# A change to a kernel

A Trainium2 kernel in raw Bass. Each change is traced through the code before it is run; then its result is given, and at the end why.

## The inputs

From the reference program:

~~~python
D_MODEL = 1024
BATCH = 1
SEQ = 256
DEPTH = 2
GRID_W = 64
CTX_LEN = 256
N_MIXERS = 4
Q_BLOCK = 128
ROPE_BASE = 10000.0
EPS = 1e-6
ADA_CHUNKS = 6
RET_HEADS = 4
RET_DK = D_MODEL // RET_HEADS
RET_DV = 2 * RET_DK
RET_CHUNK = 128
DIFF_HEADS = 8
DIFF_DH = D_MODEL // (2 * DIFF_HEADS)
DIFF_DV = 2 * DIFF_DH
NA_HEADS = 16
NA_DH = D_MODEL // NA_HEADS
NA_WIN_H = 8
NA_WIN_W = 16
MLA_HEADS = 16
MLA_Q_RANK = 256
MLA_KV_RANK = 128
MLA_NOPE = 64
MLA_ROPE = 32
MLA_V = 64
MLA_QK = MLA_NOPE + MLA_ROPE
FFN_HIDDEN = -(-8 * D_MODEL // (3 * 256)) * 256
N_MIXERS_2 = 2
D_FF = 4 * D_MODEL
CONV_WIDTH = 31
CONV_DIM = D_MODEL
MLSTM_INNER = 2 * D_MODEL
MLSTM_HEADS = 4
MLSTM_HEAD_DIM = MLSTM_INNER // MLSTM_HEADS
QKV_CONV_WIDTH = 5
CHUNK = 128
N_A = (DEPTH + 1) // 2
N_B = DEPTH // 2
ALPHA = (2 * DEPTH) ** 0.25
BETA = (8 * DEPTH) ** -0.25
LN_EPS = 1e-5
_drawn_inputs = setup_inputs
def setup_inputs(seed=0):
    out = dict(first_inputs(seed))
    for name, value in second_inputs(seed + 1).items():
        if name != "x":
            out[name + "_2"] = value
    return out
def setup_inputs(seed=0):
    import zlib
    import numpy as np
    out = dict(_drawn_inputs(seed))
    spreads = {}
    factors = {'ret_norm_g': 8.0,
     'diff_q_norm_g': 8.0,
     'diff_k_norm_g': 8.0,
     'diff_lambda': 8.0,
     'diff_subln_g': 24.052,
     'ada_b_2': 2.995,
     'conv_b_pw1_2': 8.0,
     'conv_b_dw_2': 8.0,
     'conv_ln_g_2': 35.719,
     'conv_ln_b_2': 41.824,
     'conv_b_pw2_2': 22.635,
     'ml_b_conv_2': 8.0,
     'ml_b_o_2': 26.115,
     'ml_gn_g_2': 28.546,
     'ml_skip_2': 28.586}
    for name, (base, spread) in spreads.items():
        noise = np.random.default_rng([zlib.crc32(name.encode()), seed]).standard_normal(out[name].shape)
        drawn = base * np.exp(spread * noise) if base else spread * noise
        out[name] = __import__('jax').numpy.asarray(drawn.astype(out[name].dtype))
    for name, factor in factors.items():
        out[name] = (out[name] * factor).astype(out[name].dtype)
    return out
~~~

## The kernel

This version passes the check below. Parts that the changes do not touch are left out, as marked.

~~~python
import math
from contextlib import ExitStack
import numpy as np
import concourse.bass as bass
from concourse import mybir
P = 128
D = 1024
LAT = 256
CTX = 256
TOK = LAT + CTX
DC = D // P
GRID_W = 64
RET_HEADS, RET_DK, RET_DV = 4, 256, 512
DIFF_HEADS, DIFF_DH, DIFF_DV = 8, 64, 128
FFN = 2816
FFN_C = FFN // P
MLP_HALF_C = 16
CONV_W, CONV_ROWS = 31, LAT // GRID_W
# ... lines 19 to 21 left out
CONV_OUT = CONV_IN - 2 * CONV_PAD
CONV_CTX = CONV_ROWS * ROW_PADDED
ML_INNER, ML_HEADS, ML_DH, ML_TAPS = 2048, 4, 512, 5
MLC = ML_INNER // P
ML_IN = LAT + CTX + 2 * (ML_TAPS - 1)
ML_OUT = ML_IN - (ML_TAPS - 1)
ML_CTX = LAT + ML_TAPS - 1
# ... lines 29 to 31 left out
ADA_TILES = 48
PHASES = [("ret_qk", 16), ("ret_v", 16), ("ret_g", 16), ("ret_out", 16), ("ffn0_in", 44), ("ffn0_out", 22),
          ("diff_qk", 16), ("diff_v", 8), ("diff_out", 8), ("ffn1_in", 44), ("ffn1_out", 22),
          ("pw1", 16), ("pw2", 8),
          ("mlp0a_in", 16), ("mlp0a_out", 16), ("mlp0b_in", 16), ("mlp0b_out", 16),
          ("up_x", 16), ("up_z", 16), ("ml_v", 32), ("ml_o", 64), ("ml_q", 32), ("ml_k", 32), ("down", 16),
          ("mlp1a_in", 16), ("mlp1a_out", 16), ("mlp1b_in", 16), ("mlp1b_out", 16)]
FIRST = {}
_n = 0
for _name, _count in PHASES:
    FIRST[_name] = _n
    _n += _count
N_TILES = _n
# ... lines 45 to 52 stand in the diff
_n = 0
for _name, _count in VEC_LAYOUT:
# ... lines 55 to 61 stand in the diff
    ACT = mybir.ActivationFunctionType
    ALU = mybir.AluOpType
    AX = mybir.AxisListType
    MUL, ADD, SUB, MAX, MIN = ALU.mult, ALU.add, ALU.subtract, ALU.max, ALU.min
    ctx = ExitStack()
    with ctx:
        base = (nc.sbuf_base + 31) // 32 * 32
        def at(name, shape, offset, dt=F32):
            return nc.alloc_sbuf_tensor_at(name, shape, dt, offset=base + offset)
        K = 1024
        RAW = at("w_raw", [P, SLOTS, 1024], 0)
# ... lines 73 to 75 left out
        H_AT, ARENA, TMP_AT, CONST_AT = 64 * K, 96 * K, 192 * K, 202 * K
        HHI = at("h_hi", [P, DC, TOK], H_AT, F32R)
        HLO = at("h_lo", [P, DC, TOK], H_AT + 16 * K, F32R)
        TMP = at("tmp", [P, 2560], TMP_AT)
        IDENT = at("ident", [P, P], CONST_AT)
        ONES = at("ones", [P, P], CONST_AT + 512)
# ... lines 82 to 87 stand in the diff
        ROPE = at("ret_rope", [P, 2, 2, LAT], ARENA + 64 * K)
        DECAY_E = at("ret_dist", [P, 6, 512], H_AT)
# ... lines 90 to 92 left out
        RSTAT = at("ret_stat", [P, 32], H_AT + 30 * K)
        LG = at("log_gamma", [P, 8], H_AT + 30 * K + 256)
        YHI = at("ret_y_hi", [P, 16, TOK], ARENA, F32R)
# ... lines 96 to 101 stand in the diff
        DO = at("diff_o", [P, 8, LAT], ARENA + 40 * K)
# ... lines 103 to 115 left out
        DCOL = at("diff_col", [P, 64], ARENA + 88 * K)
        CIN = at("conv_in", [P, 8, CONV_IN], ARENA)
        CACC = at("conv_acc", [P, 2, CONV_OUT], ARENA + 24 * K)
# ... lines 119 to 121 left out
        XMHI = at("xm_hi", [P, MLC, TOK], ARENA, F32R)
        XMLO = at("xm_lo", [P, MLC, TOK], ARENA + 32 * K, F32R)
# ... lines 124 to 126 left out
        MOG = at("ml_o_grp", [P, 2, 2, 1024], ARENA + 80 * K)
# ... lines 128 to 133 stand in the diff
        ROWS = at("ml_rows", [4, 16, 512], ARENA + 32 * K)
# ... lines 135 to 137 left out
        MO2 = at("ml_o2", [P, 2, 4096], H_AT)
# ... lines 139 to 145 stand in the diff
        GN_STATS, GN_AGGR = TMP[:, COLS_AT + 64:COLS_AT + 112], TMP[:, COLS_AT + 112:COLS_AT + 128]
        GN_VAR, GN_RSTD = TMP[:, COLS_AT + 128:COLS_AT + 136], TMP[:, COLS_AT + 136:COLS_AT + 144]
        GN_NMR = TMP[:, COLS_AT + 144:COLS_AT + 152]
# ... lines 149 to 154 stand in the diff
        def S(name):
            if name not in sems:
# ... lines 157 to 163 stand in the diff
            a = layer * 2 * ADA_TILES + (chunk * DC + c) * 2 + stream
# ... lines 165 to 167 left out
            return STREAMS[:T // LAT]
# ... lines 169 to 175 stand in the diff
                with eng.Fori(0, n) as i:
                    for s in range(body):
                        f(i * body + s, i, s)
            else:
                for s in range(n * body):
                    f(s, 0, s)
            for s in range(total - n * body):
                f(n * body + s, n, s)
        class Chain:
            def __init__(self, eng, sem):
                self.eng, self.sem, self.at = eng, sem, 0
            def __call__(self, ins):
                self.at = self.at + 1
                ins.then_inc(self.sem, 1)
                self.eng.wait_ge(self.sem, self.at)
# ... lines 191 to 212 stand in the diff
        @block.gpsimd
        def _(pool):
            pool.dma_start(VECS[:, :], vecs_d).then_inc(S("vecs_in"), 16)
            pool.dma_start(X[:, :, :], x_t).then_inc(S("x_in"), 16)
# ... lines 217 to 225 left out
            pool.wait_ge(S("tile_done"), FIRST["ret_g"] + COUNT["ret_g"])
# ... lines 227 to 229 left out
            pool.wait_ge(S("tile_done"), FIRST["ffn0_out"] + COUNT["ffn0_out"])
# ... lines 231 to 239 left out
            pool.wait_ge(S("tile_done"), FIRST["ffn1_out"] + COUNT["ffn1_out"])
# ... lines 241 to 251 left out
            for g in range(4):
                pool.wait_ge(S("o_done"), 4 * (g + 1))
                pool.dma_start(o_spill[:, :, 1024 * g:1024 * (g + 1)], MOG[:, g % 2, :, :])\
                    .then_inc(S(f"o_spilled{g % 2}"), 16)
# ... lines 256 to 269 stand in the diff
            mm = nc.tensor.matmul
# ... lines 271 to 289 left out
                    last.then_inc(S("tile_done"), 1)
                tiles(pe, COUNT[ph], body, tile)
            def gemm_cols(ph, T, hi, lo, ready, ready_base):
                g0, n = FIRST[ph], COUNT[ph]
                for k in range(n):
                    slot = (g0 + k) % SLOTS
                    pe.wait_ge(S("w_lo_done"), g0 + k + 1)
                    pe.wait_ge(S(ready), ready_base + k + 1)
                    for o in range(DC):
                        last = split_mm(PS[o][:, 0:T], w(slot, o * P, P), (hi[:, k, 0:T], lo[:, k, 0:T]),
                                        k == 0, k == n - 1)
                        if k == n - 1 and o < DC - 1:
                            last.then_inc(S("bank_done"), 1)
                    last.then_inc(S("tile_done"), 1)
# ... lines 304 to 317 left out
                    last.then_inc(S("tile_done"), 1)
# ... lines 319 to 323 left out
            def feature_sums(z, T, ready, ready_base, bank):
                for c in range(DC):
# ... lines 326 to 345 stand in the diff
# ... lines 346 to 387 left out
            def ffn(layer, T, q, m, xbase, in_free):
# ... lines 389 to 391 left out
# ... lines 392 to 398 stand in the diff
            pe.wait_ge(S("var_done"), 3)
            pe.wait_ge(S("diff_tab_in"), 32)
            g0 = FIRST["diff_qk"]
# ... lines 402 to 413 left out
                    last.then_inc(S("tile_done"), 1)
# ... lines 415 to 535 left out
                    last.then_inc(S("tile_done"), 1)
# ... lines 537 to 558 left out
            for d in range(2):
                for j in range(6):
                    row = ROWS[0:4, 12 + d, j * P:(j + 1) * P] if j < 4 else \
                        ROWS[0:4, 14 + d, (j - 4) * P:(j - 3) * P]
# ... lines 563 to 569 stand in the diff
                    if n >= 2:
                        pe.wait_ge(S("rb_copy"), n - 1)
                    mm(PS[5 + n % 2][:, 0:LAT], ROWS[0:4, 10, h * P:(h + 1) * P], ROWS[0:4, 14 + d, LAT:2 * LAT],
# ... lines 573 to 579 stand in the diff
# ... lines 580 to 612 left out
        def _(act):
            def f(out, in_, func, **kw):
                return nc.scalar.activation(out, in_, func, **kw)
# ... lines 616 to 619 left out
                    act.wait_ge(S("tile_done"), n - LOOKAHEAD)
                f(WHI[:, slot, :], RAW[:, slot, :], ACT.Copy).then_inc(S("w_hi_done"), 1)
            def hi_ahead(ph, t, s):
                n0 = FIRST[ph] + LOOKAHEAD
                hi(t + n0, (n0 + s) % SLOTS, first=isinstance(t, int) and t + n0 < SLOTS)
            def weights_only(ph):
                tiles(act, COUNT[ph], SLOTS, lambda t, i, s: hi_ahead(ph, t, s))
# ... lines 627 to 634 left out
            def h_hi(m, T):
                for c in range(DC):
                    act.wait_ge(S("raw_done"), m * DC + c + 1)
                    f(HHI[:, c, 0:T], tmp(c % 2, T), ACT.Copy).then_inc(S("h_hi_done"), 1)
            def log_sigmoid(q, a, e, u, l):
                act.wait_ge(S("ls_abs"), q + 1)
                f(e, a, ACT.Exp, scale=-1.0).then_inc(S("ls_exp"), 1)
# ... lines 642 to 648 stand in the diff
# ... lines 649 to 660 left out
                act.wait_ge(S("tile_done"), t + (FIRST["ret_g"] + 1))
# ... lines 662 to 683 left out
            for c in range(16):
                f(YHI[:, c, :], RG[:, c, :], ACT.Copy).then_inc(S("ret_y_hi_done"), 1)
            weights_only("ret_out")
            def ffn(layer, T, q, m, x0):
# ... lines 688 to 693 stand in the diff
                    if s % 2 == 0:
                        act.wait_ge(S("tile_done"), t + (FIRST[ph] + 1))
                        act.wait_ge(S(f"ffn{layer}_g_free"), p + 3)
# ... lines 697 to 703 stand in the diff
# ... lines 704 to 757 left out
                    act.wait_ge(S("tile_done"), FIRST["pw1"] + t + 1)
# ... lines 759 to 783 left out
                        act.wait_ge(S("tile_done"), t + (FIRST[ph] + 1))
# ... lines 785 to 795 left out
                act.wait_ge(S("tile_done"), t + (FIRST["up_x"] + 1))
# ... lines 797 to 800 left out
                act.wait_ge(S("tile_done"), t + (FIRST["up_z"] + 1))
# ... lines 802 to 804 left out
            for c in range(MLC):
                act.wait_ge(S("vt_tr"), c + 1)
# ... lines 807 to 827 stand in the diff
            for n in range(8):
                act.wait_ge(S("rb_mm"), n + 1)
                f(X[:, n, LAT:TOK], PS[5 + n % 2][:, 0:LAT], ACT.Copy).then_inc(S("rb_copy"), 1)
# ... lines 831 to 854 left out
        def _(dve):
# ... lines 856 to 858 left out
            def lo(n, slot):
                dve.wait_ge(S("w_hi_done"), n + 1)
                V.tensor_tensor(WLO[:, slot, :], RAW[:, slot, :], WHI[:, slot, :].bitcast(F32), SUB)\
                    .then_inc(S("w_lo_done"), 1)
# ... lines 863 to 870 stand in the diff
                    dve.wait_ge(S("bank_done"), banks[0])
                else:
                    dve.wait_ge(S("tile_done"), FIRST[ph] + tiles_in)
# ... lines 874 to 914 left out
            def log_sigmoid(q, x, a, e, u, l, t1, out):
# ... lines 916 to 924 left out
# ... lines 925 to 947 stand in the diff
            dve.wait_ge(S("rope_in"), 16)
            rot = tmp(4, LAT)
            for t in range(16):
                lo_ahead("ret_qk", t, t)
                dve.wait_ge(S("tile_done"), FIRST["ret_qk"] + t + 1)
# ... lines 953 to 957 left out
# ... lines 958 to 970 stand in the diff
                V.tensor_scalar(RG[:, t, :], RG[:, t, :], VECS[:, bass.ds(t + VEC["ret_norm_g"], 1)], None, MUL)\
# ... lines 972 to 977 left out
            for h in range(RET_HEADS):
# ... lines 979 to 1004 left out
                for t in range(4):
                    dve.wait_ge(S("on_t_done"), 4 * h + t + 1)
                    y = RG[:, 4 * h:4 * h + 4, t * P:(t + 1) * P]
                    V.tensor_tensor(y, PS[7][:, :].rearrange("p (f n) -> p f n", f=4), y, MUL)\
                        .then_inc(S("ret_y_done"), 1)
            dve.wait_ge(S("ret_y_done"), 16)
            for c in range(16):
# ... lines 1012 to 1025 stand in the diff
                        dve.wait_ge(S("tile_done"), t + (FIRST[ph] + 1))
# ... lines 1027 to 1038 stand in the diff
            modulate(2, TOK, 1, 0, True)
            dve.wait_ge(S("diff_tab_in"), 32)
            for t in range(16 + 3):
# ... lines 1042 to 1044 left out
                    dve.wait_ge(S("tile_done"), FIRST["diff_qk"] + t + 1)
# ... lines 1046 to 1066 left out
                if 0 <= u < 16:
                    dst = DK[:, u, 0:LAT] if u < 8 else DQ[:, u - 8, :]
                    dve.wait_ge(S("dqk_rot"), u + 1)
                    V.tensor_tensor(DRT[:, :], PS[6 + u % 2][:, 0:LAT], D_SIN, MUL)
# ... lines 1071 to 1078 stand in the diff
            own(V.tensor_tensor(DLAM[:, 0:64], DLAM[:, 0:64], DLAM[:, 64:128], MUL))
# ... lines 1080 to 1113 left out
                    V.tensor_copy(DO[:, h, :], PS[6 + h % 2][:, 0:LAT]).then_inc(S("d_ocopy"), 1)
            for h in range(DIFF_HEADS + 1):
# ... lines 1116 to 1122 left out
                if 0 <= g:
                    dve.wait_ge(S("do_std"), g + 1)
# ... lines 1125 to 1131 stand in the diff
            modulate(4, TOK, 2, 0, False, alpha=TOK)
# ... lines 1133 to 1138 left out
                dve.wait_ge(S("tile_done"), FIRST["pw1"] + t + 1)
# ... lines 1140 to 1181 left out
            def mlp(j, T, q, m, ln, x0):
                layer = 2 + j
                norm_x(ln, q, T, "ln1_g", "ln1_b", j)
                modulate(m, T, layer, 3, False, alpha=T)
                for n, half in enumerate("ab"):
# ... lines 1187 to 1192 stand in the diff
                        dve.wait_ge(S("m_sq_done"), t + (done + 1))
# ... lines 1194 to 1201 stand in the diff
# ... lines 1202 to 1215 left out
            GT = tmp(4)[0:16, :]
            def gate_add(n, mms):
                dve.wait_ge(S("gate_mm"), mms)
                if n == 0:
                    ins = V.tensor_scalar(GT, PS[0][0:16, :], vec("b_gate")[0:16, :], None, ADD)
                else:
                    ins = V.tensor_tensor(GT, PS[0][0:16, :], GT, ADD)
                ins.then_inc(S("gate_acc"), 1)
# ... lines 1224 to 1232 stand in the diff
                    bank_ready("ml_o", n, 4, 16 * (g + 1))
# ... lines 1234 to 1263 stand in the diff
                    bank_ready("ml_q", o, 8, MLC * (grp + 1))
# ... lines 1265 to 1271 stand in the diff
# ... lines 1272 to 1309 left out
            for h in range(ML_HEADS):
# ... lines 1311 to 1327 left out
                for d in range(2):
                    for t in range(2):
# ... lines 1330 to 1336 left out
# ... lines 1337 to 1343 stand in the diff
                own(V.tensor_tensor(MH[:, 0, t, :], MH[:, 0, t, :], MH[:, 1, t, :], ADD))
# ... lines 1345 to 1348 left out
            V.tensor_scalar(GN_VAR, GN_AGGR[:, 1:16:2], LN_EPS, None, ADD).then_inc(S("gn_var"), 1)
# ... lines 1350 to 1356 stand in the diff
# ... lines 1357 to 1381 left out
    consts = np.stack([ident, ones, tri_f, tri_b])
# ... lines 1383 to 1402 left out
def _rows(w):
    n = w.shape[1] // P
    return w.reshape(DC, P, n, P).transpose(2, 1, 0, 3).reshape(n, P, 1024)
def _pairs(a, b):
    return np.stack([a, b], axis=1).reshape(-1, P, 1024)
# ... lines 1408 to 1410 left out
def _chunks(v):
    return v.reshape(-1, P).T
def kernel(**inputs):
# ... lines 1414 to 1423 left out
    ret, diff, pw1 = a["ret_w_in"][0], a["diff_w_in"][0], a["conv_w_pw1_2"][0]
    up = a["ml_w_up_2"][0]
    diff_rows = _rows(diff[:, :2048])
    parts = [_rows(ret[:, :2048]), _cols(ret[:, 2048:4096]), _rows(ret[:, 4096:]), _cols(a["ret_w_out"][0]),
# ... lines 1428 to 1430 left out
             _cols(a["ml_w_q_2"][0]), _cols(a["ml_w_k_2"][0]), _cols(a["ml_w_down_2"][0]), *mlp(1),
# ... lines 1432 to 1443 stand in the diff
        "ret_norm_g": _chunks(a["ret_norm_g"][0]),
        "diff_q_g": np.tile(a["diff_q_norm_g"][0], 2)[:, None],
        "diff_k_g": np.tile(a["diff_k_norm_g"][0], 2)[:, None],
# ... lines 1447 to 1453 stand in the diff
        "b_dw": _chunks(a["conv_b_dw_2"][0]),
# ... lines 1455 to 1465 left out
    vecs = np.concatenate([named[name] for name, _ in VEC_LAYOUT], axis=1)
    assert vecs.shape == (P, N_VEC)
    consts, ret_rope, ret_decay, diff_tab, sel = _constants()
# ... lines 1469 to 1475 stand in the diff
# ... lines 1476 to 1483 left out
~~~

## The check

Each version is built for the chip and then run in the instruction-level simulator with its race detector on. The run must end, and the outputs must be finite and agree with the reference within bounds. A version can fail by a data race, a semaphore race, a deadlock, NaN or inf, wrong values, a read of memory that it has not written, or a refusal by the build. The simulator fills memory that was never written with NaN and refuses most reads of bytes that still belong to an earlier tile. The race detector takes semaphore waits and drains, with what follows from them, as order. Queue order serves between TensorE's matmuls and transposes, except in the row-tile case below; on another engine it does not order a compute instruction's write after an earlier compute instruction's read, whatever the distance. It also counts as data races, when nothing orders them, two engines on one PSUM bank and 32-partition quadrant, reads included; two matmuls from different row tiles of one tiling mode into one bank and quadrant; and two Pool instructions in which different Q7 cores both read or both write the same 16 partitions, the cores being counted from each operand's start partition. A wait on an engine's compute instruction covers its earlier compute instructions. Most reads of SBUF or PSUM bytes last written under another tensor's name are refused, padding included.

## Change 1, to the kernel above

~~~diff
--- before.py
+++ after.py
@@ -45,8 +45,9 @@
 COUNT = dict(PHASES)
 SLOTS = 4
 LOOKAHEAD = SLOTS - 1
+ADA_FIRST = 16
 VEC_LAYOUT = [("ret_norm_g", 16), ("diff_q_g", 1), ("diff_k_g", 1), ("subln_g", 1), ("ada_b", 4 * ADA_TILES),
-              ("c", 32), ("decay", 8), ("b_pw1", 16), ("w_dw", 8 * CONV_W), ("b_dw", 8), ("conv_ln_g", 8),
+              ("decay", 8), ("b_pw1", 16), ("w_dw", 8 * CONV_W), ("b_dw", 8), ("conv_ln_g", 8),
               ("conv_ln_b", 8), ("b_pw2", 8), ("ln1_g", 16), ("ln1_b", 16), ("ln2_g", 16), ("ln2_b", 16),
               ("ml_b_conv", 16), ("ml_w_conv", 16 * ML_TAPS), ("gn_g", 16), ("skip", 16), ("b_gate", 1)]
 VEC = {}
@@ -55,7 +56,7 @@
     VEC[_name] = _n
     _n += _count
 N_VEC = _n
-def program(nc, weights, ada, x_t, ctx2_t, vecs_d, consts_d, ret_rope_d, ret_decay_d, diff_tab_d, lam_d,
+def program(nc, weights, ada, c_rows_d, x_t, ctx2_t, vecs_d, consts_d, ret_rope_d, ret_decay_d, diff_tab_d, lam_d,
             b_o_d, w_gate_d, sel_d, out_d):
     F32 = mybir.dt.float32
     F32R = mybir.dt.float32r
@@ -82,6 +83,14 @@
         MOD = at("mod", [P, 4 * 2 * ADA_TILES], CONST_AT + 1024)
         VECS = at("vecs", [P, N_VEC], CONST_AT + 1024 + 1536)
         assert base + CONST_AT + 1024 + 1536 + 4 * N_VEC <= nc.sbuf_usable_end
+        def ada_area(name, offset):
+            return (at(f"ada_junk_{name}", [P, 1024], offset), at(f"ada_ring_{name}", [P, 2, 1024], offset + 4 * K),
+                    at(f"ada_rows_{name}", [P, 2, 1024], offset + 12 * K))
+        C_ROWS = at("c_rows", [P, 4, 1024], ARENA + 80 * K)
+        AREA_A = (at("ada_junk_a", [P, 1024], ARENA + 68 * K), at("ada_ring_a", [P, 2, 1024], ARENA + 72 * K),
+                  C_ROWS[:, 0:2, :])
+        AREA_B, AREA_E, AREA_F = (ada_area("b", H_AT), ada_area("e", ARENA + 44 * K), ada_area("f", ARENA + 64 * K))
+        ADA_RAW = at("ada_first", [P, ADA_FIRST, 1024], ARENA)
         QK = at("ret_qk_sb", [P, 16, TOK], ARENA)
         RV = at("ret_v_sb", [P, 4, 2048], ARENA + 32 * K)
         RG = at("ret_gate", [P, 16, TOK], ARENA + 64 * K)
@@ -96,6 +105,8 @@
         YLO = at("ret_y_lo", [P, 16, TOK], ARENA + 32 * K, F32R)
         FHI = at("ffn_hi", [P, FFN_C, TOK], ARENA, F32R)
         FLO = at("ffn_lo", [P, FFN_C, TOK], ARENA + FFN_C * TOK * 4, F32R)
+        FHI1 = at("ffn1_hi", [P, FFN_C, LAT], ARENA, F32R)
+        FLO1 = at("ffn1_lo", [P, FFN_C, LAT], ARENA + FFN_C * LAT * 4, F32R)
         DQ = at("diff_q", [P, 8, LAT], ARENA)
         DK = at("diff_k", [P, 8, TOK], ARENA + 8 * K)
         DV = at("diff_v", [P, 4, 1024], ARENA + 24 * K)
@@ -128,6 +139,7 @@
         XCL = at("ml_xc_lat", [P, MLC, LAT], ARENA + 64 * K)
         MQ = at("ml_q", [P, MLC, LAT], ARENA + 80 * K)
         MQC = at("ml_q_ctx", [P, 8, LAT], TMP_AT)
+        XC = at("ml_xc", [P, MLC, TOK], H_AT)
         MK = at("ml_k", [P, MLC, TOK], H_AT)
         MV2 = at("ml_v2", [P, 4, 2048], ARENA)
         MH = at("ml_h", [P, 2, 2, 2048], ARENA + 32 * K)
@@ -139,7 +151,7 @@
         MZ2 = at("ml_z2", [P, MLC, LAT], ARENA + 80 * K)
         MYHI = at("ml_y_hi", [P, MLC, LAT], ARENA, F32R)
         MYLO = at("ml_y_lo", [P, MLC, LAT], ARENA + 16 * K, F32R)
-        M_PAD, M_ACC, M_XC = TMP[:, 0:ML_IN], TMP[:, 520:520 + ML_OUT], TMP[:, 1040:1040 + TOK]
+        M_PAD, M_ACC = TMP[:, 0:ML_IN], TMP[:, 520:520 + ML_OUT]
         COLS_AT = 4 * 512
         M_COLS, M_TRI = TMP[:, COLS_AT:COLS_AT + 48], TMP[:, COLS_AT + 256:COLS_AT + 512]
         M_DEN, M_NEG = TMP[:, COLS_AT + 48:COLS_AT + 49], TMP[:, COLS_AT + 49:COLS_AT + 50]
@@ -149,6 +161,7 @@
         LS_RET = [TMP[:, COLS_AT + 8 * i:COLS_AT + 8 * i + 8] for i in range(5)]
         z_spill = nc.dram_tensor("z_spill", (P, MLC, LAT), F32).ap()
         v_spill = nc.dram_tensor("v_spill", (P, 4, 2048), F32).ap()
+        c_spill = nc.dram_tensor("c_spill", (P, 4, 1024), F32).ap()
         o_spill = nc.dram_tensor("o_spill", (P, 2, 4096), F32).ap()
         PS = [ctx.enter_context(nc.psum_tensor(f"bank{i}", [P, 512], F32)) for i in range(8)]
         sems = {}
@@ -157,7 +170,7 @@
                 sems[name] = ctx.enter_context(nc.semaphore(name))
             return sems[name]
         raw_full = [S(f"raw_full{s}") for s in range(SLOTS)]
-        ADA_ROUNDS = 4 * ADA_TILES // SLOTS
+        ada_full = [S(f"ada_full{s}") for s in range(2)]
         def vec(name, c=0, n=1):
             return VECS[:, VEC[name] + c:VEC[name] + c + n]
         def mod(layer, chunk, c, stream):
@@ -169,7 +182,7 @@
         def tmp(i, n=512):
             return TMP[:, 512 * i:512 * i + n]
         def raw_full_value(n, slot):
-            return 16 * (ADA_ROUNDS + 1) + 4 * (n - slot)
+            return 4 * (n - slot) + 16
         def tiles(eng, total, body, f):
             n = total // body
             if n > 1:
@@ -191,22 +204,70 @@
         block = ctx.enter_context(nc.Block())
         @block.sync
         def _(sp):
-            for s in range(SLOTS):
-                sp.dma_start(RAW[:, s, :], ada[s]).then_inc(raw_full[s], 16)
-            with sp.Fori(1, ADA_ROUNDS) as i:
-                for s in range(SLOTS):
-                    sp.wait_ge(S("ada_used"), i * SLOTS + (s + 1 - SLOTS))
-                    sp.dma_start(RAW[:, s, :], ada[i * SLOTS + s]).then_inc(raw_full[s], 16)
-            for s in range(SLOTS):
-                sp.wait_ge(S("ada_used"), 4 * ADA_TILES + s + 1 - SLOTS)
-                sp.dma_start(RAW[:, s, :], weights[s]).then_inc(raw_full[s], 16)
-            with sp.Fori(1, N_TILES // SLOTS) as i:
-                for s in range(SLOTS):
-                    sp.wait_ge(S("w_lo_done"), i * SLOTS + (s + 1 - SLOTS))
-                    sp.dma_start(RAW[:, s, :], weights[i * SLOTS + s]).then_inc(raw_full[s], 16)
-            for n in range(N_TILES, N_TILES + LOOKAHEAD):
+            sp.dma_start(C_ROWS[:, 0:2, :], c_rows_d[:, 0:2, :]).then_inc(S("c_rows_in"), 16)
+            for n in range(ADA_FIRST):
+                sp.dma_start(ADA_RAW[:, n, :], ada[n]).then_inc(S(f"ada_first{n // DC}"), 16)
+            for n in range(SLOTS):
+                sp.dma_start(RAW[:, n, :], weights[n]).then_inc(raw_full[n], 16)
+            sp.dma_start(C_ROWS[:, 2:4, :], c_rows_d[:, 2:4, :]).then_inc(S("c_rows2_in"), 16)
+            for n in range(SLOTS, SLOTS + LOOKAHEAD):
                 sp.wait_ge(S("w_lo_done"), n + 1 - SLOTS)
                 sp.dma_start(RAW[:, n % SLOTS, :], weights[n]).then_inc(raw_full[n % SLOTS], 16)
+            def load_ada(g, slot, area):
+                sp.dma_start(area[1][:, slot, :], ada[g + ADA_FIRST]).then_inc(ada_full[slot], 16)
+            def rows_and_ada(g, layer, area):
+                first = 0 if layer < 2 else 2
+                sp.dma_start(area[2][:, :, :], c_spill[:, first:first + 2, :]).then_inc(S("c_rows_back"), 16)
+                for slot in range(2):
+                    load_ada(g + slot, slot, area)
+            def load_phase(ph, n_ada=0, g0=0, area=None, goes_on=False):
+                n0 = FIRST[ph] + SLOTS + LOOKAHEAD
+                total = COUNT[ph] - (SLOTS if ph == PHASES[-1][0] else 0)
+                paired = n_ada if goes_on or not n_ada else n_ada - 4
+                def step(t, s, with_ada):
+                    slot = (n0 + s) % SLOTS
+                    sp.wait_ge(S("w_lo_done"), t + (n0 + 1 - SLOTS))
+                    sp.dma_start(RAW[:, slot, :], weights[t + n0]).then_inc(raw_full[slot], 16)
+                    if with_ada:
+                        sp.wait_ge(S("ada_used"), t + (g0 + 1))
+                        load_ada(t + (g0 + 2), s % 2, area)
+                tiles(sp, paired, 4, lambda t, i, s: step(t, s, True))
+                for t in range(paired, n_ada):
+                    step(t, t, t < n_ada - 2)
+                tiles(sp, total - n_ada, 4, lambda t, i, s: step(t + n_ada, s + n_ada, False))
+            for slot in range(2):
+                load_ada(slot, slot, AREA_A)
+            load_phase("ret_qk", 16, 0, AREA_A, goes_on=True)
+            sp.wait_ge(S("silu_c_done"), 2)
+            sp.dma_start(c_spill, C_ROWS[:, :, :]).then_inc(S("c_spilled"), 16)
+            load_phase("ret_v", 16, 16, AREA_A)
+            load_phase("ret_g")
+            sp.wait_ge(S("c_spilled"), 16)
+            sp.wait_ge(S("ret_y_done"), 16)
+            rows_and_ada(32, 1, AREA_B)
+            load_phase("ret_out", 16, 32, AREA_B)
+            load_phase("ffn0_in")
+            sp.wait_ge(S("tile_done"), FIRST["ffn0_out"])
+            rows_and_ada(48, 1, AREA_B)
+            load_phase("ffn0_out", 16, 48, AREA_B)
+            load_phase("diff_qk")
+            rows_and_ada(64, 1, AREA_E)
+            load_phase("diff_v", 8, 64, AREA_E)
+            sp.wait_ge(S("d_ocopy"), DIFF_HEADS)
+            rows_and_ada(72, 1, AREA_F)
+            load_phase("diff_out", 8, 72, AREA_F)
+            sp.wait_ge(S("tile_done"), FIRST["ffn1_in"])
+            rows_and_ada(80, 3, AREA_E)
+            load_phase("ffn1_in", 44, 80, AREA_E, goes_on=True)
+            load_phase("ffn1_out", 4, 124, AREA_E)
+            load_phase("pw1")
+            load_phase("pw2")
+            rows_and_ada(128, 3, AREA_F)
+            load_phase("mlp0a_in", 16, 128, AREA_F, goes_on=True)
+            load_phase("mlp0a_out", 16, 144, AREA_F, goes_on=True)
+            load_phase("mlp0b_in", 16, 160, AREA_F)
+            for ph, _ in PHASES[PHASES.index(("mlp0b_out", 16)):]:
+                load_phase(ph)
             sp.wait_ge(S("x_final"), DC)
             sp.dma_start(out_d, X[:, :, 0:LAT]).then_inc(S("out_stored"), 16)
             sp.wait_ge(S("out_stored"), 16)
@@ -256,14 +317,14 @@
             pool.wait_ge(S("tile_done"), FIRST["ml_k"] + COUNT["ml_k"])
             pool.wait_ge(S("v_spilled"), 16)
             pool.dma_start(MV2[:, :, :], v_spill).then_inc(S("v_back"), 16)
-            pool.dma_start(ROWS[0:4, 10, :], sel_d).then_inc(S("sel_in"), 16)
+            pool.dma_start(ROWS[0:4, 10, :], sel_d).then_inc(S("v_back"), 16)
             pool.wait_ge(S("rows_done"), 2)
             pool.dma_start(tmp(4)[:, 256:512], consts_d[2:4].rearrange("a p n -> p a n")).then_inc(S("tri_in"), 16)
             pool.wait_ge(S("ml_scores_done"), ML_HEADS)
             for g in range(2):
                 pool.wait_ge(S(f"o_spilled{g}"), 32)
             pool.dma_start(MO2[:, :, :], o_spill).then_inc(S("o_back"), 16)
-            pool.dma_start(MZ2[:, :, :], z_spill).then_inc(S("z_back"), 16)
+            pool.dma_start(MZ2[:, :, :], z_spill).then_inc(S("o_back"), 16)
             lo_split(7, LAT)
         @block.tensor
         def _(pe):
@@ -326,20 +387,8 @@
                     pe.wait_ge(S(ready), ready_base + c + 1)
                     last = mm(PS[bank][:, 0:T], ONES[:, :], z[:, c, 0:T], start=c == 0, stop=c == DC - 1)
                 last.then_inc(S("ln_sum_done"), 1)
-            pe.wait_ge(S("silu_c_done"), 1)
-            for blk in range(2):
-                with pe.Fori(0, 2 * ADA_TILES // 8) as i:
-                    for s in range(8):
-                        slot = s % SLOTS
-                        pe.wait_ge(raw_full[slot], i * 32 + (16 * (blk * 24 + s // SLOTS) + 16))
-                        for k in range(DC):
-                            last = mm(PS[7][:, bass.ds(i * 16 + (blk * 192 + 2 * s), 2)],
-                                      RAW[:, slot, k * P:(k + 1) * P],
-                                      vec("c", blk * 16 + 2 * k, 2), start=k == 0, stop=k == DC - 1)
-                        last.then_inc(S("ada_used"), 1)
             pe.wait_ge(S("consts_in"), 32)
             square_sums(0, TOK, 0)
-            pe.wait_ge(S("mod_done"), 1)
             pe.wait_ge(S("var_done"), 1)
             gemm_rows("ret_qk", TOK, 0, ["qk_free"], 16)
             for grp in range(2):
@@ -392,7 +441,8 @@
                 gemm_rows(f"ffn{layer}_in", T, m, in_free)
                 for name in in_free:
                     pe.wait_ge(S(name), 4 + 22)
-                gemm_cols(f"ffn{layer}_out", T, FHI, FLO, f"f_lo_done{layer}", 0)
+                fhi, flo = (FHI, FLO) if layer == 0 else (FHI1, FLO1)
+                gemm_cols(f"ffn{layer}_out", T, fhi, flo, "f_lo_done", FFN_C * layer)
             ffn(0, TOK, 1, 1, 8, ["ffn0_a_free", "ffn0_g_free"])
             pe.wait_ge(S("x_upd"), 16)
             square_sums(2, TOK, 0)
@@ -563,7 +613,7 @@
                     last = mm(PS[4][:, (d * 6 + j) * 4:(d * 6 + j) * 4 + 4], row, IDENT[0:4, 0:4],
                               start=True, stop=True)
             last.then_inc(S("ml_cols"), 1)
-            pe.wait_ge(S("sel_in"), 16)
+            pe.wait_ge(S("v_back"), 32)
             for d in range(2):
                 for h in range(ML_HEADS):
                     n = d * 4 + h
@@ -573,7 +623,6 @@
                        start=True, stop=True).then_inc(S("rb_mm"), 1)
             pe.wait_ge(S("rb_copy"), 8)
             pe.wait_ge(S("ml_cols_copy"), 1)
-            pe.wait_ge(S("v_back"), 16)
             for h in range(ML_HEADS):
                 if h:
                     pe.wait_ge(S("ml_p"), 4 * h)
@@ -642,7 +691,10 @@
                 act.wait_ge(S("ls_u"), q + 1)
                 f(l, u, ACT.Ln).then_inc(S("ls_ln"), 1)
             act.wait_ge(S("vecs_in"), 16)
-            f(vec("c", 0, 32), vec("c", 0, 32), ACT.Silu).then_inc(S("silu_c_done"), 1)
+            act.wait_ge(S("c_rows_in"), 16)
+            f(C_ROWS[:, 0:2, :], C_ROWS[:, 0:2, :], ACT.Silu).then_inc(S("silu_c_done"), 1)
+            act.wait_ge(S("c_rows2_in"), 16)
+            f(C_ROWS[:, 2:4, :], C_ROWS[:, 2:4, :], ACT.Silu).then_inc(S("silu_c_done"), 1)
             act.wait_ge(S("x_in"), 16)
             for n in range(LOOKAHEAD):
                 hi(n, n, first=True)
@@ -688,6 +740,7 @@
                 squares(q, T, X, "x_upd", x0)
                 h_hi(m, T)
                 ph = f"ffn{layer}_in"
+                fhi = FHI if layer == 0 else FHI1
                 def tile(t, i, s):
                     hi_ahead(ph, t, s)
                     p = i * 4 + s // 2
@@ -697,7 +750,7 @@
                         f(tmp(3 + s // 2 % 2, T), PS[s][:, 0:T], ACT.Silu).then_inc(S(f"ffn{layer}_a_free"), 1)
                     else:
                         act.wait_ge(S(f"ffn{layer}_g_free"), p + 5)
-                        f(FHI[:, p, 0:T], tmp(s // 2 % 2, T), ACT.Copy).then_inc(S(f"f_hi_done{layer}"), 1)
+                        f(fhi[:, p, 0:T], tmp(s // 2 % 2, T), ACT.Copy).then_inc(S("f_hi_done"), 1)
                 tiles(act, COUNT[ph], 8, tile)
                 weights_only(f"ffn{layer}_out")
             ffn(0, TOK, 1, 1, 0)
@@ -807,21 +860,28 @@
                 if c >= 2:
                     act.wait_ge(S("gate_mm"), c - 1)
                 f(tmp(c % 2), PS[1 + c % 2][:, :], ACT.Copy).then_inc(S("vt_done"), 1)
+            def x_conv(k):
+                act.wait_ge(S("mconv_done"), k + 1)
+                f(XC[:, k, 0:LAT], M_ACC[:, 0:LAT], ACT.Silu, bias=vec("ml_b_conv", k))
+                f(XC[:, k, LAT:TOK], M_ACC[:, ML_CTX:ML_CTX + CTX], ACT.Silu, bias=vec("ml_b_conv", k))\
+                    .then_inc(S("xc_done"), 1)
             for g in range(4):
                 for k in range(16):
-                    hi_ahead("ml_o", 16 * g + k, 16 * g + k)
+                    t = 16 * g + k
+                    hi_ahead("ml_o", t, t)
+                    if t >= 5 and t % 4 == 1:
+                        x_conv((t - 5) // 4)
                 for n in range(4):
                     t, half = n // 2, n % 2
                     o = MOG[:, g % 2, t, half * 512:(half + 1) * 512]
                     act.wait_ge(S("o_add"), 4 * g + n + 1)
                     f(o, o, ACT.Sigmoid).then_inc(S("o_done"), 1)
+            x_conv(MLC - 1)
+            act.wait_ge(S("tile_done"), FIRST["ml_q"])
             for k in range(32):
                 hi_ahead("ml_q", k, k)
                 if k < MLC:
-                    act.wait_ge(S("mconv_done"), k + 1)
-                    f(M_XC[:, 0:LAT], M_ACC[:, 0:LAT], ACT.Silu, bias=vec("ml_b_conv", k))
-                    own(f(M_XC[:, LAT:TOK], M_ACC[:, ML_CTX:ML_CTX + CTX], ACT.Silu, bias=vec("ml_b_conv", k)))
-                    f(XMHI[:, k, :], M_XC, ACT.Copy).then_inc(S("xc_hi_done"), 1)
+                    f(XMHI[:, k, :], XC[:, k, :], ACT.Copy).then_inc(S("xc_hi_done"), 1)
             weights_only("ml_k")
             for d in range(2):
                 log_sigmoid(1 + d, ROWS[0:4, 4, :], ROWS[0:4, 5, :], ROWS[0:4, 6, :], ROWS[0:4, 7, :])
@@ -863,8 +923,32 @@
             def lo_ahead(ph, t, s):
                 n0 = FIRST[ph] + LOOKAHEAD
                 lo(t + n0, (n0 + s) % SLOTS)
-            def weights_only(ph):
-                tiles(dve, COUNT[ph], SLOTS, lambda t, i, s: lo_ahead(ph, t, s))
+            def ada_product(a, tile, area):
+                junk, _, rows = area
+                for st in range(2):
+                    ins = V.scalar_tensor_tensor(junk[:, :] if st == 0 else tile, tile, 1.0, rows[:, st, :], MUL, MUL,
+                                                 accum_out=MOD[:, bass.ds(a * 2 + st, 1)])
+                return ins
+            def ada_tile(t, i, s, body, g0, area):
+                dve.wait_ge(ada_full[s % 2], i * (8 * body) + 16 * ((g0 + s) // 2 + 1))
+                if g0 or not isinstance(t, int) or t:
+                    dve.wait_ge(S("ada_used"), t + g0)
+                ada_product(t + (g0 + ADA_FIRST), area[1][:, s % 2, :], area).then_inc(S("ada_used"), 1)
+            def ada_finish(a0, a1):
+                for st in range(2):
+                    own(V.tensor_tensor(MOD[:, 2 * a0 + st:2 * a1:2], MOD[:, 2 * a0 + st:2 * a1:2],
+                                        vec("ada_b", a0, a1 - a0), ADD))
+                for a in range(a0, a1, DC):
+                    if a // DC % 6 in (1, 4):
+                        own(V.tensor_scalar(MOD[:, 2 * a:2 * (a + DC)], MOD[:, 2 * a:2 * (a + DC)], 1.0, None, ADD))
+            def rows_back(n):
+                dve.wait_ge(S("c_rows_back"), 16 * n)
+            def weights_only(ph, n_ada=0, g0=0, area=None):
+                def both(t, i, s):
+                    lo_ahead(ph, t, s)
+                    ada_tile(t, i, s, SLOTS, g0, area)
+                tiles(dve, n_ada, SLOTS, both)
+                tiles(dve, COUNT[ph] - n_ada, SLOTS, lambda t, i, s: lo_ahead(ph, t + n_ada, s + n_ada))
             def bank_ready(ph, o, n_banks, tiles_in):
                 if o < n_banks - 1:
                     banks[0] += 1
@@ -925,23 +1009,14 @@
                 own(V.tensor_tensor(e, e, l, ADD))
                 own(V.tensor_scalar(a, x, 0.0, None, MIN))
                 own(V.tensor_tensor(out, a, e, SUB))
+            dve.wait_ge(S("silu_c_done"), 1)
+            for n in range(ADA_FIRST):
+                dve.wait_ge(S(f"ada_first{n // DC}"), 16 * DC)
+                own(ada_product(n, ADA_RAW[:, n, :], AREA_A))
+            dve.wait_ge(S("vecs_in"), 16)
+            ada_finish(0, ADA_FIRST)
             for n in range(LOOKAHEAD):
                 lo(n, n)
-            dve.wait_ge(S("ada_used"), 4 * ADA_TILES)
-            dve.wait_ge(S("vecs_in"), 16)
-            for layer in range(4):
-                a, b = layer * 2 * ADA_TILES, (layer + 1) * 2 * ADA_TILES
-                for st in range(2):
-                    own(V.tensor_tensor(MOD[:, a + st:b:2], PS[7][:, a + st:b:2],
-                                        vec("ada_b", layer * ADA_TILES, ADA_TILES), ADD))
-                for chunk in (1, 4):
-                    scales = MOD[:, a + 2 * DC * chunk:a + 2 * DC * (chunk + 1)]
-                    last = V.tensor_scalar(scales, scales, 1.0, None, ADD)
-                    if (layer, chunk) == (3, 4):
-                        last.then_inc(S("mod_done"), 1)
-                        dve.wait_ge(S("mod_done"), 1)
-                    else:
-                        own(last)
             dve.wait_ge(S("x_in"), 16)
             variance(0, TOK, 0, EPS)
             modulate(0, TOK, 0, 0, True)
@@ -958,13 +1033,17 @@
                 dve.wait_ge(S("qk_free"), 8 + t + 1)
                 V.tensor_tensor(QK[:, t, 0:LAT], QK[:, t, 0:LAT], rot, ADD).then_inc(S("qk_rope_done"), 1)
                 dve.wait_ge(S("qk_rope_done"), t + 1)
+                ada_tile(t, 0, t, 16, 0, AREA_A)
             for grp in range(2):
                 for k in range(8):
                     lo_ahead("ret_v", 8 * grp + k, 8 * grp + k)
+                    ada_tile(8 * grp + k, 0, 8 * grp + k, 16, 16, AREA_A)
                 for b in range(8):
                     bank_ready("ret_v", b, 8, 8 * (grp + 1))
                     V.tensor_copy(RV[:, b // 2, 1024 * grp + 512 * (b % 2):1024 * grp + 512 * (b % 2) + 512],
                                   PS[b][:, :]).then_inc(S("rv_free"), 1)
+            dve.wait_ge(S("ada_used"), 32)
+            ada_finish(ADA_FIRST, 48)
             def ret_gate(t, i, s):
                 lo_ahead("ret_g", t, s)
                 dve.wait_ge(S("rg_free"), t + 9)
@@ -1012,14 +1091,20 @@
                 dve.wait_ge(S("ret_y_hi_done"), c + 1)
                 V.tensor_tensor(YLO[:, c, :], RG[:, c, :], YHI[:, c, :].bitcast(F32), SUB)\
                     .then_inc(S("ret_y_lo_done"), 1)
-            weights_only("ret_out")
+            rows_back(1)
+            weights_only("ret_out", 16, 32, AREA_B)
+            dve.wait_ge(S("ada_used"), 48)
+            ada_finish(48, 64)
             residual("ret_out", TOK, 0, 2, 0)
             def ffn(layer, T, q, m, x0):
                 variance(q, T, 0, EPS)
                 modulate(m, T, layer, 3, True)
                 ph = f"ffn{layer}_in"
+                fhi, flo = (FHI, FLO) if layer == 0 else (FHI1, FLO1)
                 def tile(t, i, s):
                     lo_ahead(ph, t, s)
+                    if layer == 1:
+                        ada_tile(t, i, s, 8, 80, AREA_E)
                     if s % 2:
                         p = i * 4 + s // 2
                         raw = tmp(s // 2 % 2, T)
@@ -1027,12 +1112,22 @@
                         dve.wait_ge(S(f"ffn{layer}_a_free"), p + 5)
                         V.tensor_tensor(raw, PS[s][:, 0:T], tmp(3 + s // 2 % 2, T), MUL)\
                             .then_inc(S(f"ffn{layer}_g_free"), 1)
-                        dve.wait_ge(S(f"f_hi_done{layer}"), p + 1)
-                        V.tensor_tensor(FLO[:, p, 0:T], raw, FHI[:, p, 0:T].bitcast(F32), SUB)\
-                            .then_inc(S(f"f_lo_done{layer}"), 1)
-                        dve.wait_ge(S(f"f_lo_done{layer}"), p + 1)
+                        dve.wait_ge(S("f_hi_done"), p + (FFN_C * layer + 1))
+                        V.tensor_tensor(flo[:, p, 0:T], raw, fhi[:, p, 0:T].bitcast(F32), SUB)\
+                            .then_inc(S("f_lo_done"), 1)
+                        dve.wait_ge(S("f_lo_done"), p + (FFN_C * layer + 1))
+                if layer == 1:
+                    rows_back(5)
                 tiles(dve, COUNT[ph], 8, tile)
-                weights_only(f"ffn{layer}_out")
+                if layer == 0:
+                    rows_back(2)
+                    weights_only("ffn0_out", 16, 48, AREA_B)
+                    dve.wait_ge(S("ada_used"), 64)
+                    ada_finish(64, 80)
+                else:
+                    weights_only("ffn1_out", 4, 124, AREA_E)
+                    dve.wait_ge(S("ada_used"), 128)
+                    ada_finish(96, 144)
                 residual(f"ffn{layer}_out", T, layer, 5, x0)
             ffn(0, TOK, 1, 1, 8)
             variance(2, TOK, 0, EPS)
@@ -1071,8 +1166,12 @@
                     own(V.tensor_tensor(dst, dst, D_COS, MUL))
                     V.tensor_tensor(dst, dst, DRT[:, :], ADD).then_inc(S("dqk_rope"), 1)
                     dve.wait_ge(S("dqk_rope"), u + 1)
+            rows_back(3)
             for k in range(8):
                 lo_ahead("diff_v", k, k)
+                ada_tile(k, 0, k, 8, 64, AREA_E)
+            dve.wait_ge(S("ada_used"), 72)
+            ada_finish(80, 88)
             for b in range(8):
                 bank_ready("diff_v", b, 8, 8)
                 V.tensor_copy(DV[:, b // 2, 512 * (b % 2):512 * (b % 2) + 512], PS[b][:, :]).then_inc(S("dv_free"), 1)
@@ -1125,7 +1224,10 @@
                     own(V.reciprocal(tmp(1 + g % 2, LAT), tmp(1 + g % 2, LAT)))
                     V.scalar_tensor_tensor(DO[:, g, :], DO[:, g, :], DCOL[:, 1:2], tmp(1 + g % 2, LAT), MUL, MUL)\
                         .then_inc(S("do_norm"), 1)
-            weights_only("diff_out")
+            rows_back(4)
+            weights_only("diff_out", 8, 72, AREA_F)
+            dve.wait_ge(S("ada_used"), 80)
+            ada_finish(88, 96)
             residual("diff_out", LAT, 1, 2, 16)
             ffn(1, LAT, 3, 3, 24)
             dve.wait_ge(S("ctx2_in"), 16)
@@ -1187,6 +1289,8 @@
                     ph, free, done = f"mlp{j}{half}_in", S(f"mlp{j}{half}_free"), 16 * (2 * j + n)
                     def tile(t, i, s):
                         lo_ahead(ph, t, s)
+                        if j == 0:
+                            ada_tile(t, i, s, 8, 128 + 32 * n, AREA_F)
                         raw, r = tmp(s % 2, T), tmp(3 + s % 2, T)
                         dve.wait_ge(S("m_relu_done"), t + (done + 1))
                         V.tensor_tensor(raw, r, r, MUL).then_inc(S("m_sq_done"), 1)
@@ -1194,8 +1298,16 @@
                         dve.wait_ge(S("m_hi_done"), t + (done + 1))
                         V.tensor_tensor(MLO[:, t, 0:T], raw, MHI[:, t, 0:T].bitcast(F32), SUB).then_inc(free, 1)
                         dve.wait_ge(free, t + 9)
+                    if j == 0 and n == 0:
+                        rows_back(6)
                     tiles(dve, 16, 8, tile)
-                    weights_only(f"mlp{j}{half}_out")
+                    if j == 0 and n == 0:
+                        weights_only("mlp0a_out", 16, 144, AREA_F)
+                    else:
+                        weights_only(f"mlp{j}{half}_out")
+                    if j == 0 and n == 1:
+                        dve.wait_ge(S("ada_used"), 176)
+                        ada_finish(144, 192)
                     residual(f"mlp{j}{half}_out", T, layer, 5, x0 + 8 * n)
                 norm_x(ln + 1, q + 1, T, "ln2_g", "ln2_b", j, final=j == 1)
             mlp(0, TOK, 5, 5, 1, 40)
@@ -1224,9 +1336,29 @@
                 dve.wait_ge(S("gate_acc"), n + 1)
             gate_add(0, 16)
             dve.wait_ge(S("b_o_in"), 16)
+            own(V.memset(M_PAD, 0.0))
+            dve.wait_ge(S("v_spilled"), 16)
+            def conv_chunk(k):
+                for dst, cols in ((2, slice(0, LAT)), (ML_CTX + 2, slice(LAT, TOK))):
+                    last = V.tensor_tensor(M_PAD[:, dst:dst + LAT], XMHI[:, k, cols].bitcast(F32),
+                                           XMLO[:, k, cols].bitcast(F32), ADD)
+                own(last)
+                if k:
+                    dve.wait_ge(S("xc_done"), k)
+                for j in range(ML_TAPS):
+                    x_j, w_j = M_PAD[:, j:j + ML_OUT], vec("ml_w_conv", k * ML_TAPS + j)
+                    if j == 0:
+                        own(V.tensor_scalar(M_ACC, x_j, w_j, None, MUL))
+                    elif j < ML_TAPS - 1:
+                        own(V.scalar_tensor_tensor(M_ACC, x_j, w_j, M_ACC, MUL, ADD))
+                    else:
+                        V.scalar_tensor_tensor(M_ACC, x_j, w_j, M_ACC, MUL, ADD).then_inc(S("mconv_done"), 1)
+                        dve.wait_ge(S("mconv_done"), k + 1)
             for g in range(4):
                 for k in range(16):
                     lo_ahead("ml_o", 16 * g + k, 16 * g + k)
+                    if k % 4 == 3:
+                        conv_chunk(4 * g + k // 4)
                 if g >= 2:
                     dve.wait_ge(S(f"o_spilled{g % 2}"), 16)
                 for n in range(4):
@@ -1234,30 +1366,17 @@
                     a = 1024 * g + 512 * (n % 2)
                     V.tensor_tensor(MOG[:, g % 2, n // 2, 512 * (n % 2):512 * (n % 2) + 512], PS[4 * (g % 2) + n][:, :],
                                     BO[:, a:a + 512], ADD).then_inc(S("o_add"), 1)
-            own(V.memset(M_PAD, 0.0))
-            dve.wait_ge(S("o_add"), 16)
             for grp in range(2):
                 for k in range(MLC):
                     lo_ahead("ml_q", MLC * grp + k, MLC * grp + k)
-                    if grp:
-                        continue
-                    for dst, cols in ((2, slice(0, LAT)), (ML_CTX + 2, slice(LAT, TOK))):
-                        own(V.tensor_tensor(M_PAD[:, dst:dst + LAT], XMHI[:, k, cols].bitcast(F32),
-                                            XMLO[:, k, cols].bitcast(F32), ADD))
-                    for j in range(ML_TAPS):
-                        x_j, w_j = M_PAD[:, j:j + ML_OUT], vec("ml_w_conv", k * ML_TAPS + j)
-                        if j == 0:
-                            own(V.tensor_scalar(M_ACC, x_j, w_j, None, MUL))
-                        elif j < ML_TAPS - 1:
-                            own(V.scalar_tensor_tensor(M_ACC, x_j, w_j, M_ACC, MUL, ADD))
-                        else:
-                            V.scalar_tensor_tensor(M_ACC, x_j, w_j, M_ACC, MUL, ADD).then_inc(S("mconv_done"), 1)
-                    dve.wait_ge(S("xc_hi_done"), k + 1)
-                    own(V.tensor_copy(XCL[:, k, :], M_XC[:, 0:LAT]))
-                    V.tensor_tensor(XMLO[:, k, :], M_XC, XMHI[:, k, :].bitcast(F32), SUB).then_inc(S("xc_lo_done"), 1)
-                    dve.wait_ge(S("xc_lo_done"), k + 1)
-                for g in range(2):
-                    dve.wait_ge(S(f"o_spilled{g}"), 32)
+                    if grp == 0:
+                        dve.wait_ge(S("xc_hi_done"), k + 1)
+                        V.tensor_tensor(XMLO[:, k, :], XC[:, k, :], XMHI[:, k, :].bitcast(F32), SUB)\
+                            .then_inc(S("xc_lo_done"), 1)
+                if grp == 0:
+                    for g in range(2):
+                        dve.wait_ge(S(f"o_spilled{g}"), 32)
+                    own(V.tensor_copy(XCL[:, :, :], XC[:, :, 0:LAT]))
                 if grp:
                     dve.wait_ge(S("gate_mm"), 32)
                 for o in range(DC):
@@ -1265,7 +1384,6 @@
                     V.tensor_copy(MQ[:, 8 * grp + o, :], PS[o][:, 0:LAT])
                     V.tensor_copy(MQC[:, o, :], PS[o][:, LAT:TOK]).then_inc(S("q_done"), 1)
                 gate_add(1 + grp, 16 + 16 * (grp + 1))
-            dve.wait_ge(S("v_spilled"), 16)
             for grp in range(2):
                 for k in range(MLC):
                     lo_ahead("ml_k", MLC * grp + k, MLC * grp + k)
@@ -1337,7 +1455,7 @@
                         V.tensor_scalar(MH[:, d, t, 512 * h:512 * (h + 1)], PS[6 + n % 2][:, :], den, None, MUL)\
                             .then_inc(S("ml_h_done"), 1)
                         dve.wait_ge(S("ml_h_done"), n + 1)
-            dve.wait_ge(S("o_back"), 16)
+            dve.wait_ge(S("o_back"), 32)
             for t in range(2):
                 for d in range(2):
                     own(V.tensor_tensor(MH[:, d, t, :], MH[:, d, t, :], MO2[:, t, 2048 * d:2048 * (d + 1)], MUL))
@@ -1350,7 +1468,6 @@
             dve.wait_ge(S("gn_std"), 1)
             own(V.reciprocal(GN_RSTD, GN_VAR))
             V.scalar_tensor_tensor(GN_NMR, GN_AGGR[:, 0:16:2], -1.0, GN_RSTD, MUL, MUL).then_inc(S("gn_nmr"), 1)
-            dve.wait_ge(S("z_back"), 16)
             for c in range(MLC):
                 y = tmp(c % 2, LAT)
                 if c >= 2:
@@ -1432,12 +1549,13 @@
              np.zeros((LOOKAHEAD, P, 1024), f32)]
     weights = np.concatenate(parts)
     assert weights.shape[0] == N_TILES + LOOKAHEAD
-    ada = np.concatenate([_rows(a["ada_w"][0]), _rows(a["ada_w"][1]), _rows(a["ada_w_2"][0]), _rows(a["ada_w_2"][1])])
+    ada = np.concatenate([w.T.reshape(ADA_TILES, P, D) for w in (a["ada_w"][0], a["ada_w"][1],
+                                                                 a["ada_w_2"][0], a["ada_w_2"][1])])
+    c_rows = np.broadcast_to(np.stack([a["c"][0], a["c_ctx"], a["c_2"][0], a["c_ctx_2"]])[None], (P, 4, D))
     def tokens(x):
         return x.T.reshape(DC, P, -1).transpose(1, 0, 2)
     x_t = np.concatenate([tokens(a["x"][0]), tokens(a["ctx"][0])], axis=2)
     ctx2_t = tokens(a["ctx_2"][0])
-    c_cols = [np.stack([_chunks(a["c" + s][0]), _chunks(a["c_ctx" + s])], axis=2).reshape(P, 16) for s in ("", "_2")]
     b_gate = np.zeros((P, 1), f32)
     b_gate[:16, 0] = a["ml_b_gate_2"][0]
     named = {
@@ -1447,7 +1565,6 @@
         "subln_g": a["diff_subln_g"][0][:, None],
         "ada_b": np.concatenate([_chunks(a["ada_b"][0]), _chunks(a["ada_b"][1]), _chunks(a["ada_b_2"][0]),
                                  _chunks(a["ada_b_2"][1])], axis=1),
-        "c": np.concatenate(c_cols, axis=1),
         "decay": np.broadcast_to(a["ret_decay_logit"][0].reshape(1, 8), (P, 8)),
         "b_pw1": _chunks(a["conv_b_pw1_2"][0]),
         "w_dw": a["conv_w_dw_2"][0].T.reshape(DC, P, CONV_W).transpose(1, 0, 2).reshape(P, -1),
@@ -1469,7 +1586,7 @@
     lam = np.broadcast_to(a["diff_lambda"][0].reshape(1, 256), (P, 256))
     b_o = np.broadcast_to(a["ml_b_o_2"][0].reshape(1, 4096), (P, 4096))
     w_gate = a["ml_w_gate_2"][0].reshape(3, MLC, P, 16).transpose(2, 0, 1, 3).reshape(P, 3, 256)
-    arrays = {"weights": weights, "ada": ada, "x_t": x_t, "ctx2_t": ctx2_t, "vecs": vecs, "consts": consts,
+    arrays = {"weights": weights, "ada": ada, "c_rows": c_rows, "x_t": x_t, "ctx2_t": ctx2_t, "vecs": vecs, "consts": consts,
               "ret_rope": ret_rope, "ret_decay": ret_decay, "diff_tab": diff_tab, "lam": lam, "b_o": b_o,
               "w_gate": w_gate, "sel": sel}
     arrays = {k: np.ascontiguousarray(v) for k, v in arrays.items()}
~~~

### Trace

1. Hunks in order.
- Constants: `ADA_FIRST = 16`; `c` leaves VEC_LAYOUT, so VECS shrinks by 32 columns.
- New SBUF: C_ROWS at ARENA+80K, AREA_A, B, E and F, ADA_RAW at ARENA, FHI1/FLO1, and XC at H_AT. M_XC goes, and `c_spill` is new in DRAM.
- Semaphores: ada_full0/1 are new, and raw_full starts at 16.
- Sync queue: rewritten into phases that carry ada tiles.
- Pool: sel and z loads are counted on v_back and o_back.
- PE: the ada matmuls on PS[7] go, ffn1 reads FHI1/FLO1, and v_back is awaited at 32.
- ACT: two Silu calls on C_ROWS; x_conv moves into ml_o.
- DVE: ada_product, ada_tile, ada_finish, rows_back; conv_chunk moves into ml_o; f_hi_done and f_lo_done are shared by both layers.
- Host: ada is transposed, c_rows added.

2. Arithmetic form. `w.T.reshape(ADA_TILES, P, D)` gives tile a its 128 output features on partitions and 1024 inputs on the free axis. The product with a row of silu(c), summed by `accum_out`, lands in MOD column 2a+st. c_rows holds c, c_ctx, c_2, c_ctx_2, and `first = 0 if layer < 2 else 2` picks the pair. ada_finish adds the bias at MOD[2a+st], then 1.0 for chunks 1 and 4. The values agree with the old matmul. All operands are fp32 in SBUF on VectorE, and both tensor inputs start at partition 0, so the cross-quadrant hang cannot arise.

3. Ring counts. `dve.wait_ge(ada_full[s % 2], i * (8 * body) + 16 * ((g0 + s) // 2 + 1))`. For g=0 slot 0 needs 16; for g=1 slot 1 needs 16; for g=15 slot 1 needs 128, its eighth load. In ffn1 (body 8, g0=80) trip i=2, s=3 is g=99: 128+16·42=800=16·50, and 99 is slot 1's 50th load. The remainder i=5, s=3 is g=123: 320+16·42=992=16·62, correct. Can a ring's next load pass the count early? `sp.wait_ge(S("ada_used"), t + (g0 + 1))` precedes load g+2, so each slot has one load in flight. The counts hold.

4. Load coverage. ret_qk with goes_on loads up to g=17, then ret_v (g0=16, paired 12, remainder to t<14) ends at 31. rows_and_ada(32) brings 32 and 33. ffn1_in reaches 125 and ffn1_out adds 126 and 127. mlp0a_in starts from 128 and 129, the chain reaches 161 in mlp0a_out, and mlp0b_in ends at 175. Adding the first 16 gives 192. rows_back values 1 to 6 match the six calls in order. No starvation here.

5. The new pair of instructions in ada_product, first trip: DVE waits for silu_c_done 1 and ada_first0 at 128, then `own(ada_product(0, ADA_RAW[:, 0, :], AREA_A))`. Inside:
- st=0: out `junk[:, :]`, inputs `tile` and rows[:, 0, :].
- st=1: out `tile`, inputs `tile` and rows[:, 1, :].

Is anything between st=0's read of `tile` and st=1's write of it? The loop body holds only the instruction; `own` wraps the returned one, st=1, so its increment and wait come after both. In ada_tile the `.then_inc(S("ada_used"), 1)` is likewise on st=1. The check says that queue order on an engine other than TensorE does not order a write after an earlier read. The 4 KiB of ADA_RAW tile 0 are therefore read and then overwritten with no semaphore or drain between them. Reading and writing one tensor in place inside st=1 is not the trouble; the separate earlier instruction is. This is a data race, on every tile, beginning with the first.

6. Does junk have the same difficulty? Tile 1's st=0 rewrites junk after tile 0's wait, because `own` or `dve.wait_ge(S("ada_used"), t + g0)` comes first, and that wait covers the earlier instruction. Only `tile` is exposed.

7. Spill of C_ROWS. Sync issues `sp.dma_start(c_spill, C_ROWS[:, :, :]).then_inc(S("c_spilled"), 16)` after `silu_c_done` 2, at the end of ret_qk's loads. It reads ARENA+80K to 96K. RG is [P,16,TOK] at ARENA+64K, 2 KiB per row, so RG[:, 8..15] is exactly those bytes. Who waits on c_spilled before RG is written? The name is new, and the diff prints one wait, on sync, after `load_phase("ret_g")` has issued all its loads. ret_gate waits on `rg_free`, and ACT on tile_done of ret_g; these descend from weight loads issued behind the spill. The Trainium skill's DMA page says two DMAs through one engine are not ordered in their completion, so a later weight load's semaphore proves nothing about the spill. The write of RG row 8 is unordered with the spill's read: a second data race, met later.

8. AREA_A against RG and the other early overlaps. DVE's last ring tile g=31 precedes the group-1 rv_free increments in its stream, and `dve.wait_ge(S("ada_used"), 32)` stands before ret_gate. PE's exact rv_free waits are in left-out lines. ROPE occupies 64K to 68K and junk starts at 68K, so they are disjoint. QK overlays ADA_RAW, but PE starts ret_qk only after var_done 1, behind every `own` of the 16 first tiles.

9. ml_o convolution. conv_chunk(k) waits for xc_done k before rewriting M_ACC; ACT's x_conv(k) waits for mconv_done k+1. DVE finishes chunk 0 at t=3; ACT calls x_conv(0) at t=5. Chunk 1 at t=7 needs xc_done 1, and ACT reaches it after hi_ahead of t=5. At group ends, g=0's t=15 is chunk 3, needing xc_done 3, given by x_conv(2) at t=13. No cycle. M_PAD is rewritten only after mconv_done covers the last tap. The two M_PAD copies write disjoint columns. XC (32K at H_AT) is completely written before XMHI reads it, with ACT waiting on FIRST["ml_q"] tile_done, though ACT's reads of XC follow its own writes: the hi_ahead waits on raw_full/tile counts stand between. Whether one of them covers the last x_conv(15) is not decided by printed lines, since the xc_done increment has no ACT wait: `x_conv(MLC - 1)` is followed by a tile_done wait, which is PE's count. XMHI[:, 0] does not depend on chunk 15; `XMHI[:, 15]` comes fifteen trips later, again unwaited on that semaphore. This is a possible further race of the same letter.

10. Merged semaphores. v_back reaches 32 only when both MV2 and sel have landed, and both consumers wait for 32. o_back is likewise 32 for MO2 and MZ2. f_hi_done and f_lo_done at layer 1 start from FFN_C=22. All close.

11. Weighing. The read-then-write of `tile` in ada_product holds on every schedule and is DVE's first work. The C_ROWS spill against RG is a second and independent race. No shape, space or value fault appears before them. The forecast is a data race, reported first between the st=0 and st=1 instructions on ADA_RAW tile 0.

Verdict before the run: it fails with a data race (chance of passing: 6 in 100).

### Result

The version failed with a semaphore race.

~~~text
SemaphoreRace: SP (I-769) increments semaphore 105:ada_full1 from 640 to 656 and is not ordered after DVE (I-20955)'s wait for it >= 640, which can be met by SP (I-761) (incremented it to 640) and also by this update: on hardware the wait may pass after either.
~~~

## Trying a fix

The message says that SP's increment of ada_full1 from 640 to 656 can meet DVE's wait for 640. Slot 1 takes the odd ring tiles, 16 a load: 640 is its 40th load, g = 79, and 656 its 41st, g = 81. In `load_phase("diff_out", 8, 72, AREA_F)` the steps t = 6 and 7 carry no ada load, so SP's last `ada_used` wait is 78. Its last `w_lo_done` wait is met by `lo_ahead` at t = 7, which DVE issues before the `ada_tile` of g = 79, and `tile_done` at FIRST["ffn1_in"] needs earlier weights still. The added `rows_and_ada(80, 3, AREA_E)` therefore runs free of that wait. Step 3 looked only inside chains. SP needs `ada_used` at 80 there; before 32, 48, 64, 72 and 128 later DVE progress is already awaited.

~~~diff
--- before.py
+++ after.py
@@ -258,4 +258,5 @@
             load_phase("diff_out", 8, 72, AREA_F)
             sp.wait_ge(S("tile_done"), FIRST["ffn1_in"])
+            sp.wait_ge(S("ada_used"), 80)
             rows_and_ada(80, 3, AREA_E)
             load_phase("ffn1_in", 44, 80, AREA_E, goes_on=True)
~~~

The 80th `ada_used` increment sits on g = 79's product, behind DVE's wait for 640, so both increments of tiles 80 and 81 now follow it. No cycle arises: loads 78 and 79 are issued earlier, and DVE reaches 80 without anything that SP issues later. No semaphore or byte is added. The main risk is a hidden data race: `ada_product` reads `tile` at st = 0 and writes it at st = 1 with no wait, as step 5 says. Chance of passing: 50 in 100.

The patched version passed the check.

The patch cures the fault: tile 81's load now follows the product of g = 79, so DVE's wait for 640 cannot count it. The run confirms the whole program under the check; it was not run on a chip. The reload of the rows and of tiles 80 and 81 can no longer overlap the last diff_out product. The hidden data race that the forecast feared was not reported. No other printed restart needs mending.

## Why change 1 failed

The rule is the check's: on a semaphore that only DMA loads raise, an increment that a wait did not count must be ordered after that wait, or after the increments that the wait did count. Neither held at this restart. The Trainium skill's DMA page gives the rule substance: with two DMAs in flight on one semaphore, the later one's early completions can fill the count. A chip could then read the earlier tile partly stale (not run). The E and F rings are disjoint, so the shared count is the fault.

Before the change, each reload of a slot waited on `ada_used` until the slot's previous tile had been used, and the first weight loads did the same through `4 * ADA_TILES + s + 1 - SLOTS`.

The trace in hindsight. Step 3 failed: "so each slot has one load in flight". It tested only `step`'s wait and never the first loads of a chain. Step 4 passed over `rows_and_ada` counting coverage, not order. The printed helper has no `ada_used` wait. At g=80, setting the last wait value 78 against the DVE order of `lo_ahead` then `ada_tile` shows the gap.

Step 5's race, which step 11 says "holds on every schedule" and forecasts as the first report, is not what was reported. The patched version keeps both instructions of `ada_product` and passes, so the check does not count them as a fault; what satisfies the detector there is left open. Step 6's "Only `tile` is exposed" falls with it. Step 11's verdict was therefore wrong in kind: the run failed, but with a semaphore race.

Step 7 misread the DMA page: within one ring, a later packet's write comes after an earlier packet's read. The spill reads C_ROWS, and ret_g's weights are loaded behind it over the same 128 partitions, so they order it before RG is written. Step 11 repeats this false race as "a second and independent race". The patched version keeps this, and step 9's possible XC race, without a report.

To carry over. When a ring of DMA loads shares one semaphore per slot and is restarted for a new phase, check that the restart's first load in each slot is ordered after the consumer's last wait on that semaphore, or after the completion of the loads which that wait counts. A signal that the consumer sends just before that wait does not give the first order.
